# Reordering of the TensorE work inside each trip of the attention pipeline (masks, first, second and fifth turns, value products, first output-projection passes)

A Trainium2 kernel in raw Bass, reviewed for correctness before it was run.

## The reference

~~~python
import jax, jax.numpy as jnp
from jax import lax
import numpy as np
D_MODEL = 1024
BATCH = 1
SEQ = 512
DEPTH = 2
CTX_LEN = 256
GRID_W = 64
HEAD_DIM = 64
GLA_HEADS = 4
GLA_DK = 32
GLA_DV = 64
GLA_RANK = 16
GLA_TAU = 16.0
GLA_CHUNK = 64
NAT_HEADS = 4
NAT_WIN_ROWS = 8
NAT_WIN_COLS = 16
SWA_Q_HEADS = 8
SWA_KV_HEADS = 2
SWA_WINDOW = 128
SWA_BLOCK = SWA_WINDOW
ROPE_BASE = 10000.0
N_EXPERTS = 16
EXPERT_FF = 1024
CAPACITY_FACTOR = 2
NORM_EPS = 1e-6
GLA_WIDTH = GLA_HEADS * GLA_DV
NAT_WIDTH = NAT_HEADS * HEAD_DIM
SWA_WIDTH = SWA_Q_HEADS * HEAD_DIM
MIX_WIDTH = GLA_WIDTH + NAT_WIDTH + SWA_WIDTH
KV_WIDTHS = (GLA_HEADS * GLA_DK, GLA_WIDTH, GLA_RANK, GLA_RANK, NAT_WIDTH, NAT_WIDTH, SWA_KV_HEADS * HEAD_DIM, SWA_KV_HEADS * HEAD_DIM)
Q_WIDTHS = (GLA_HEADS * GLA_DK, GLA_WIDTH, NAT_WIDTH, SWA_WIDTH)
KV_WIDTH = sum(KV_WIDTHS)
IN_WIDTH = KV_WIDTH + sum(Q_WIDTHS)
kernel_name = 'hybrid_dit_gla_natten_swa_ecmoe'
def _split(a, widths):
    idx = np.cumsum(widths)[:-1].tolist()
    return jnp.split(a, idx, axis=-1)
def _heads(a, n):
    return a.reshape(a.shape[0], a.shape[1], n, -1)
def _flip(a):
    return jnp.flip(a, axis=1)
def rms_norm(x, gain):
    xf = x.astype(jnp.float32)
    y = xf * lax.rsqrt(jnp.mean(xf * xf, axis=-1, keepdims=True) + NORM_EPS)
    return (y * gain.astype(jnp.float32)).astype(x.dtype)
def modulate(x, shift, scale):
    return x * (1 + scale) + shift
def _rope_axis(x, pos):
    half = x.shape[-1] // 2
    freqs = ROPE_BASE ** (-jnp.arange(half, dtype=jnp.float32) / half)
    ang = pos.astype(jnp.float32)[:, None] * freqs
    cos = jnp.cos(ang)[:, None, :]
    sin = jnp.sin(ang)[:, None, :]
    xf = x.astype(jnp.float32)
    x1, x2 = xf[..., :half], xf[..., half:]
    return jnp.concatenate([x1 * cos - x2 * sin, x2 * cos + x1 * sin], axis=-1).astype(x.dtype)
def axial_rope(x):
    t = jnp.arange(x.shape[1])
    half = x.shape[-1] // 2
    return jnp.concatenate([_rope_axis(x[..., :half], t // GRID_W), _rope_axis(x[..., half:], t % GRID_W)], axis=-1)
def gla_log_decay(a_low, w_up, b_up):
    z = (a_low @ w_up + b_up).astype(jnp.float32)
    la = jax.nn.log_sigmoid(z) / GLA_TAU
    return la.reshape(la.shape[0], la.shape[1], GLA_HEADS, GLA_DK)
def gla_chunk_scan(q, k, v, log_a, s0):
    bsz, t, h, _ = q.shape
    nc = t // GLA_CHUNK
    def to_chunks(a):
        return a.reshape(bsz, nc, GLA_CHUNK, *a.shape[2:]).swapaxes(0, 1)
    causal = jnp.tril(jnp.ones((GLA_CHUNK, GLA_CHUNK), dtype=bool))[None, :, :, None, None]
    def step(state, inp):
        qc, kc, vc, lc = inp
        cum = jnp.cumsum(lc, axis=1)
        inter = jnp.einsum('bchk,bhkv->bchv', qc * jnp.exp(cum), state)
        diff = jnp.where(causal, cum[:, :, None] - cum[:, None, :], -jnp.inf)
        scores = jnp.einsum('bihk,bjhk,bijhk->bhij', qc, kc, jnp.exp(diff))
        intra = jnp.einsum('bhij,bjhv->bihv', scores, vc)
        last = cum[:, -1]
        state = jnp.exp(last)[..., None] * state + jnp.einsum('bjhk,bjhv->bhkv', kc * jnp.exp(last[:, None] - cum), vc)
        return state, inter + intra
    s_fin, o = lax.scan(step, s0, (to_chunks(q), to_chunks(k), to_chunks(v), to_chunks(log_a)))
    return o.swapaxes(0, 1).reshape(bsz, t, h, v.shape[-1]), s_fin
def gla_bidir(q, k, v, la_f, la_b, s0_f, s0_b):
    o_f, s_f = gla_chunk_scan(q, k, v, la_f, s0_f)
    o_b, s_b = gla_chunk_scan(_flip(q), _flip(k), _flip(v), _flip(la_b), s0_b)
    return o_f + _flip(o_b), s_f, s_b
def gla_final_state(k, v, log_a):
    cum = jnp.cumsum(log_a, axis=1)
    return jnp.einsum('bthk,bthv->bhkv', k * jnp.exp(cum[:, -1:] - cum), v)
def gla_group_out(o, gate, gain, dtype):
    o = rms_norm(o, gain)
    return (o.reshape(o.shape[0], o.shape[1], -1) * jax.nn.silu(gate.astype(jnp.float32))).astype(dtype)
def neighborhood_attention(q, k, v, k_ctx, v_ctx, rpb):
    bsz, s, h, d = q.shape
    rows = s // GRID_W
    wr = min(NAT_WIN_ROWS, rows)
    n_loc = wr * NAT_WIN_COLS
    qg = q.reshape(bsz, rows, GRID_W, h, d)
    kg = k.reshape(bsz, rows, GRID_W, h, d)
    vg = v.reshape(bsz, rows, GRID_W, h, d)
    cols = jnp.arange(GRID_W)
    col_start = jnp.clip(cols - NAT_WIN_COLS // 2, 0, GRID_W - NAT_WIN_COLS)
    col_idx = col_start[:, None] + jnp.arange(NAT_WIN_COLS)
    col_bias_idx = col_idx - cols[:, None] + NAT_WIN_COLS - 1
    scale = d ** -0.5
    def row_block(r):
        r_start = jnp.clip(r - wr // 2, 0, rows - wr)
        q_r = lax.dynamic_index_in_dim(qg, r, axis=1, keepdims=False)
        k_nb = lax.dynamic_slice_in_dim(kg, r_start, wr, axis=1)[:, :, col_idx]
        v_nb = lax.dynamic_slice_in_dim(vg, r_start, wr, axis=1)[:, :, col_idx]
        s_loc = jnp.einsum('bchd,brckhd->bhcrk', q_r, k_nb).astype(jnp.float32) * scale
        row_bias_idx = r_start + jnp.arange(wr) - r + NAT_WIN_ROWS - 1
        bias = rpb[:, row_bias_idx][:, :, col_bias_idx]
        s_loc = s_loc + bias.transpose(0, 2, 1, 3).astype(jnp.float32)[None]
        s_ctx = jnp.einsum('bchd,bmhd->bhcm', q_r, k_ctx).astype(jnp.float32) * scale
        logits = jnp.concatenate([s_loc.reshape(bsz, h, GRID_W, n_loc), s_ctx], axis=-1)
        p = jax.nn.softmax(logits, axis=-1).astype(v.dtype)
        p_loc = p[..., :n_loc].reshape(bsz, h, GRID_W, wr, NAT_WIN_COLS)
        return (jnp.einsum('bhcrk,brckhd->bchd', p_loc, v_nb)
                + jnp.einsum('bhcm,bmhd->bchd', p[..., n_loc:], v_ctx))
    out = lax.map(row_block, jnp.arange(rows))
    return out.transpose(1, 0, 2, 3, 4).reshape(bsz, s, h * d)
def sliding_window_attention(q, k, v, k_ctx, v_ctx, sink):
    bsz, s, hq, d = q.shape
    hkv = k.shape[2]
    g = hq // hkv
    nb = s // SWA_BLOCK
    n_loc = 3 * SWA_BLOCK
    m = k_ctx.shape[1]
    scale = d ** -0.5
    qb = q.reshape(bsz, nb, SWA_BLOCK, hkv, g, d)
    def band(a):
        ap = jnp.pad(a, ((0, 0), (SWA_BLOCK, SWA_BLOCK), (0, 0), (0, 0)))
        ab = ap.reshape(bsz, nb + 2, SWA_BLOCK, hkv, d)
        return jnp.concatenate([ab[:, :-2], ab[:, 1:-1], ab[:, 2:]], axis=2)
    kb, vb = band(k), band(v)
    blk = jnp.arange(nb)[:, None] * SWA_BLOCK
    q_pos = (blk + jnp.arange(SWA_BLOCK))[:, :, None]
    k_pos = (blk - SWA_BLOCK + jnp.arange(n_loc))[:, None, :]
    valid = (jnp.abs(k_pos - q_pos) <= SWA_WINDOW) & (k_pos >= 0) & (k_pos < s)
    s_loc = jnp.einsum('bnqhgd,bnkhd->bnhgqk', qb, kb).astype(jnp.float32) * scale
    s_loc = jnp.where(valid[None, :, None, None], s_loc, -jnp.inf)
    s_ctx = jnp.einsum('bnqhgd,bmhd->bnhgqm', qb, k_ctx).astype(jnp.float32) * scale
    sink_col = jnp.broadcast_to(sink.astype(jnp.float32).reshape(1, 1, hkv, g, 1, 1), (bsz, nb, hkv, g, SWA_BLOCK, 1))
    p = jax.nn.softmax(jnp.concatenate([s_loc, s_ctx, sink_col], axis=-1), axis=-1).astype(v.dtype)
    out = (jnp.einsum('bnhgqk,bnkhd->bnqhgd', p[..., :n_loc], vb)
           + jnp.einsum('bnhgqm,bmhd->bnqhgd', p[..., n_loc:n_loc + m], v_ctx))
    return out.reshape(bsz, s, hq * d)
def dense_ctx_attention(q, k, v, sink):
    bsz, m, hq, d = q.shape
    hkv = k.shape[2]
    g = hq // hkv
    n_keys = k.shape[1]
    qg = q.reshape(bsz, m, hkv, g, d)
    logits = jnp.einsum('bqhgd,bkhd->bhgqk', qg, k).astype(jnp.float32) * d ** -0.5
    if sink is not None:
        sink_col = jnp.broadcast_to(sink.astype(jnp.float32).reshape(1, hkv, g, 1, 1), (bsz, hkv, g, m, 1))
        logits = jnp.concatenate([logits, sink_col], axis=-1)
    p = jax.nn.softmax(logits, axis=-1)[..., :n_keys].astype(v.dtype)
    return jnp.einsum('bhgqk,bkhd->bqhgd', p, v).reshape(bsz, m, hq * d)
def token_mixers(h, hc, w_in, a_up, a_bias, gla_gain, rpb, sink, update_ctx):
    f32 = jnp.float32
    bsz = h.shape[0]
    (gk, gv, gaf, gab, nk, nv, sk, sv, gq, gg, nq, sq) = _split(h @ w_in, KV_WIDTHS + Q_WIDTHS)
    if update_ctx:
        (cgk, cgv, cgaf, cgab, cnk, cnv, csk, csv, cgq, cgg, cnq, csq) = _split(hc @ w_in, KV_WIDTHS + Q_WIDTHS)
    else:
        (cgk, cgv, cgaf, cgab, cnk, cnv, csk, csv) = _split(hc @ w_in[:, :KV_WIDTH], KV_WIDTHS)
    ck = _heads(cgk, GLA_HEADS).astype(f32)
    cv = _heads(cgv, GLA_HEADS).astype(f32)
    cla_f = gla_log_decay(cgaf, a_up[0], a_bias[0])
    cla_b = gla_log_decay(cgab, a_up[1], a_bias[1])
    if update_ctx:
        cq = _heads(cgq, GLA_HEADS).astype(f32) * GLA_DK ** -0.5
        zero = jnp.zeros((bsz, GLA_HEADS, GLA_DK, GLA_DV), f32)
        co, s_f, s_b = gla_bidir(cq, ck, cv, cla_f, cla_b, zero, zero)
    else:
        s_f = gla_final_state(ck, cv, cla_f)
        s_b = gla_final_state(_flip(ck), _flip(cv), _flip(cla_b))
    q = _heads(gq, GLA_HEADS).astype(f32) * GLA_DK ** -0.5
    k = _heads(gk, GLA_HEADS).astype(f32)
    v = _heads(gv, GLA_HEADS).astype(f32)
    la_f = gla_log_decay(gaf, a_up[0], a_bias[0])
    la_b = gla_log_decay(gab, a_up[1], a_bias[1])
    o, _, _ = gla_bidir(q, k, v, la_f, la_b, s_f, s_b)
    gla_lat = gla_group_out(o, gg, gla_gain, h.dtype)
    nk_c, nv_c = _heads(cnk, NAT_HEADS), _heads(cnv, NAT_HEADS)
    nat_lat = neighborhood_attention(_heads(nq, NAT_HEADS), _heads(nk, NAT_HEADS), _heads(nv, NAT_HEADS), nk_c, nv_c, rpb)
    sk_c, sv_c = _heads(csk, SWA_KV_HEADS), _heads(csv, SWA_KV_HEADS)
    swa_lat = sliding_window_attention(axial_rope(_heads(sq, SWA_Q_HEADS)), axial_rope(_heads(sk, SWA_KV_HEADS)),
                                       _heads(sv, SWA_KV_HEADS), sk_c, sv_c, sink)
    lat = jnp.concatenate([gla_lat, nat_lat, swa_lat], axis=-1)
    if not update_ctx:
        return lat, None
    ctx_out = jnp.concatenate([
        gla_group_out(co, cgg, gla_gain, hc.dtype),
        dense_ctx_attention(_heads(cnq, NAT_HEADS), nk_c, nv_c, None),
        dense_ctx_attention(_heads(csq, SWA_Q_HEADS), sk_c, sv_c, sink),
    ], axis=-1)
    return lat, ctx_out
def expert_choice_ffn(h, w_router, w_gate, w_up, w_down):
    bsz, n, _ = h.shape
    cap = CAPACITY_FACTOR * n // N_EXPERTS
    aff = jax.nn.softmax(jnp.einsum('bnd,de->bne', h, w_router).astype(jnp.float32), axis=-1)
    g, idx = lax.top_k(aff.transpose(0, 2, 1), cap)
    bidx = jnp.arange(bsz)[:, None, None]
    xs = h[bidx, idx]
    hid = jax.nn.silu(jnp.einsum('becd,edf->becf', xs, w_gate)) * jnp.einsum('becd,edf->becf', xs, w_up)
    y = jnp.einsum('becf,efd->becd', hid, w_down) * g[..., None].astype(h.dtype)
    return jnp.zeros_like(h).at[bidx, idx].add(y)
def setup_inputs(seed: int = 0) -> dict:
    key = jax.random.key(seed)
    ks = jax.random.split(key, 18)
    def nrm(k, shape, scale):
        return jax.random.normal(k, shape, jnp.float32) * scale
    return {
        'x': nrm(ks[0], (BATCH, SEQ, D_MODEL), 1.0),
        'c': nrm(ks[1], (BATCH, D_MODEL), 1.0),
        'ctx': nrm(ks[2], (BATCH, CTX_LEN, D_MODEL), 1.0),
        'c_ctx': nrm(ks[3], (D_MODEL,), 1.0),
        'w_mod': nrm(ks[4], (DEPTH, D_MODEL, 6 * D_MODEL), 0.5 * D_MODEL ** -0.5),
        'b_mod': nrm(ks[5], (DEPTH, 6 * D_MODEL), 0.02),
        'norm_gains': 1.0 + nrm(ks[6], (DEPTH, 4, D_MODEL), 0.05),
        'w_in': nrm(ks[7], (DEPTH, D_MODEL, IN_WIDTH), D_MODEL ** -0.5),
        'w_out': nrm(ks[8], (DEPTH, MIX_WIDTH, D_MODEL), MIX_WIDTH ** -0.5),
        'gla_a_up': nrm(ks[9], (DEPTH, 2, GLA_RANK, GLA_HEADS * GLA_DK), GLA_RANK ** -0.5),
        'gla_a_bias': 1.0 + nrm(ks[10], (DEPTH, 2, GLA_HEADS * GLA_DK), 0.5),
        'gla_norm': 1.0 + nrm(ks[11], (DEPTH, GLA_DV), 0.05),
        'nat_rpb': nrm(ks[12], (DEPTH, NAT_HEADS, 2 * NAT_WIN_ROWS - 1, 2 * NAT_WIN_COLS - 1), 0.02),
        'swa_sink': nrm(ks[13], (DEPTH, SWA_Q_HEADS), 0.5),
        'w_router': nrm(ks[14], (DEPTH, D_MODEL, N_EXPERTS), D_MODEL ** -0.5),
        'w_gate': nrm(ks[15], (DEPTH, N_EXPERTS, D_MODEL, EXPERT_FF), D_MODEL ** -0.5),
        'w_up': nrm(ks[16], (DEPTH, N_EXPERTS, D_MODEL, EXPERT_FF), D_MODEL ** -0.5),
        'w_down': nrm(ks[17], (DEPTH, N_EXPERTS, EXPERT_FF, D_MODEL), EXPERT_FF ** -0.5),
    }
def reference(x, c, ctx, c_ctx, w_mod, b_mod, norm_gains, w_in, w_out, gla_a_up, gla_a_bias, gla_norm,
              nat_rpb, swa_sink, w_router, w_gate, w_up, w_down):
    xc = ctx
    for l in range(DEPTH):
        update_ctx = l < DEPTH - 1
        mod = jax.nn.silu(c) @ w_mod[l] + b_mod[l]
        mod_c = jax.nn.silu(c_ctx) @ w_mod[l] + b_mod[l]
        sh_a, sc_a, gt_a, sh_f, sc_f, gt_f = jnp.split(mod[:, None, :], 6, axis=-1)
        csh_a, csc_a, cgt_a, csh_f, csc_f, cgt_f = jnp.split(mod_c, 6, axis=-1)
        g_pre_a, g_post_a, g_pre_f, g_post_f = norm_gains[l]
        h = modulate(rms_norm(x, g_pre_a), sh_a, sc_a)
        hc = modulate(rms_norm(xc, g_pre_a), csh_a, csc_a)
        mix, mix_c = token_mixers(h, hc, w_in[l], gla_a_up[l], gla_a_bias[l], gla_norm[l], nat_rpb[l], swa_sink[l], update_ctx)
        x = x + gt_a * rms_norm(mix @ w_out[l], g_post_a)
        if update_ctx:
            xc = xc + cgt_a * rms_norm(mix_c @ w_out[l], g_post_a)
        h = modulate(rms_norm(x, g_pre_f), sh_f, sc_f)
        x = x + gt_f * rms_norm(expert_choice_ffn(h, w_router[l], w_gate[l], w_up[l], w_down[l]), g_post_f)
        if update_ctx:
            hc = modulate(rms_norm(xc, g_pre_f), csh_f, csc_f)
            xc = xc + cgt_f * rms_norm(expert_choice_ffn(hc, w_router[l], w_gate[l], w_up[l], w_down[l]), g_post_f)
    return x
_drawn_inputs = setup_inputs
def setup_inputs(seed=0):
    import zlib
    import numpy as np
    out = dict(_drawn_inputs(seed))
    spreads = {}
    factors = {'nat_rpb': 8.0, 'swa_sink': 8.0}
    for name, (base, spread) in spreads.items():
        noise = np.random.default_rng([zlib.crc32(name.encode()), seed]).standard_normal(out[name].shape)
        drawn = base * np.exp(spread * noise) if base else spread * noise
        out[name] = __import__('jax').numpy.asarray(drawn.astype(out[name].dtype))
    for name, factor in factors.items():
        out[name] = (out[name] * factor).astype(out[name].dtype)
    return out
~~~

## The kernel before

This version passed the check below.

Parts that the change does not touch are left out, as marked.

~~~python
import concourse.bass as bass
from concourse import mybir
from contextlib import ExitStack
P = 128
D = 1024
KC = D // P
LAT, CTX = 512, 256
TOK = LAT + CTX
NLT, NCT = LAT // P, CTX // P
NT = NLT + NCT
DEPTH = 2
GRID_W = 64
NAT_H, SWA_H, GLA_H = 4, 8, 4
NAT_ROWS, NAT_COLS = 8, 16
WINDOW = 128
NAT_KEYS = 2 * P
NAT_AT = [0, 64, 192, 320, 384]
NAT_PARTS = [[(0, 0, 128), (192, 128, 64)], [(0, 64, 256)], [(0, 192, 256)], [(0, 320, 128), (192, 448, 64)]]
HD = 64
DK, DV = 32, 64
TAU = 16.0
NE = 16
PAIRS = NE // 2
CAP_L, CAP_C = 2 * LAT // NE, 2 * CTX // NE
EPS = 1e-6
NEG = -1e30
SCALE = HD ** -0.5
UNIT = 4096
RING = 4
MOD_UNITS, IN_UNITS, OUT_UNITS, FFN_UNITS = 12, 5, 2, 6 * NE
CW = CAP_L + CAP_C
SLOTS = 6
MORE = 8
MOD_EARLY = 4
CTX_PAIRS = NCT * (NAT_H + SWA_H) // 2
ATT_ENDS = [CTX_PAIRS // 2, CTX_PAIRS]
MOD_GLA = [[4, 5], [22, 23]]
MOD_ATT = list(range(6, 18))
MOD_ROUTE = list(range(18, 22))
MOD_GROUPS = [(0, 4), (4, 6), (6, 12), (12, 18), (18, 22), (22, 24)]
IN_AT = [MOD_EARLY, 0]
OUT_AT = [IN_AT[0] + IN_UNITS + len(MOD_GLA[0]) + len(MOD_ATT), 0]
FFN_AT = [OUT_AT[0] + OUT_UNITS + len(MOD_ROUTE), 0]
# ... lines 44 to 46 left out
N_UNITS = FFN_AT[1] + FFN_UNITS
FFN_TURN = [FFN_AT[0] % RING, (FFN_AT[1] - FFN_UNITS) % RING]
# ... lines 49 to 57 left out
SHIFT = 2 * max(n1 - n0 - 1 for n0, n1 in MOD_GROUPS)
# ... lines 59 to 65 left out
GK, GQ, NQ, NK, SK, SQ, AL = 0, 1, 2, 4, 6, 7, 11
NFM = 12
TM_GV, TM_NV, TM_SV, TM_GG = 0, 256, 512, 640
TMW = TM_GG + 256
C_ID, C_MF, C_MB, C_COS, C_SIN, C_ROT, C_HM, C_SUM = 0, 128, 256, 384, 896, 1408, 1536, 1540
CONSTS = C_SUM + NE
P_BMOD, P_GAIN, P_AUP, P_AB, P_GG, P_SINK = 0, 48, 80, 336, 338, 402
PARAMS = P_SINK + SWA_H
UPT = NAT_H + SWA_H
PER = {"z": 2, "z_out": 2, "softplus": 2, "scan": 12, "totc": 2, "ke_arg": 2, "ke_exp": 2, "ke": 2,
# ... lines 76 to 78 left out
       "logits": 1, "logit_sub": 1, "logit_exp": 1, "aff": 1, "affT": 1, "picked": 1, "vals": 1, "pickedT": 2, "ptok": 1, "comb": 1 + NLT, "acc": NCT + 1,
       "proj": 2 * NT + 29, "proj_out": 2 * NT + 29, "scores": NT, "masked": NT, "A": NT, "o": NT, "o_out": NT,
       "s": UPT * NT // 2, "max": UPT * NT // 2, "exp": UPT * NT, "den": SWA_H * NT // 2, "recip": UPT * NT // 2, "rwide": UPT * NT // 2,
       "turn0": UPT * NT // 2, "pt0": UPT * NT // 2, "pv": UPT * NT // 2, "mix": UPT * NT // 2, "bias": 16 * NAT_H * NLT // 4, "wo": NT, "x_mid": NT,
       "acc_zero": 1, "gather": 3 * PAIRS}
PASSES = {"xT": (2 * KC, 8 + KC, 4, 4 + KC),
# ... lines 85 to 94 left out
ACT_K, DVE_K = (1, 2, 3, 4), (0, 5, 6, 7)
def before(name, l, half):
    return sum(PASSES[name][:2 * l + (half == "f")])
def bass_hybrid_dit(nc, x_all, cvec, consts, band_d, iotarow_d, params_d, nat_bias, wstream, xkeep, xn_lat, xn_ctx, acc_lat, acc_ctx, out):
    f32 = mybir.dt.float32
    u32 = mybir.dt.uint32
    ALU = mybir.AluOpType
    ACT = mybir.ActivationFunctionType
    AX = mybir.AxisListType.X
    V, S, T = nc.vector, nc.scalar, nc.tensor
    ctx = ExitStack()
    with ctx:
        def sb(name, n, dt=f32):
            return ctx.enter_context(nc.sbuf_tensor(name, [P, n], dt))
# ... lines 109 to 121 left out
        ps = ctx.enter_context(nc.psum_tensor("ps", [P, 8 * 512], f32))
# ... lines 123 to 127 left out
        X = v3(big[:, 0:NT * D], NT)
        GROW = v3(big[:, NT * D:NT * D + 2 * D], 2)
        XN = v3(big[:, 8 * D:8 * D + NT * D], NT)
        FM = v3(big[:, 0:NFM * TOK], NFM)
        TM = v3(big[:, NFM * TOK:], NT)
        NV_LAST = FM[:, AL, 0:2 * P]
        hTv = v3(hT[:, :], KC)
        ACC = v3(hT[:, :], NT)
# ... lines 136 to 145 left out
        CUM = [w(0, TOK), w(TOK, TOK)]
        E = [w((2 + i) * TOK, TOK) for i in range(6)]
        STATE = [v3(w(8 * TOK + d * NT * 256, NT * 256), NT) for d in range(2)]
        GX = 8 * TOK + 2 * NT * 256
        KET = v3(w(GX, 12 * P), 12)
        ROT = glao[:, 0:512]
        A_SB = [w(GX, 512), w(GX + 1024, 512)]
        A_TMP = w(GX + 512, 512)
        KW = 5 * P
        PR = [w(KW * i, KW) for i in range(4)]
        PTP = [v3(w(4 * KW + 2 * KW * i, 2 * KW), 2) for i in range(2)]
        BIAS = [w(8 * KW + 384 * i, 384) for i in range(4)]
        RBC = [w(8 * KW + 1536 + P * i, P) for i in range(2)]
        AST = w(8960, 96)
        MODROW = w(9056, 512)
        GLA_ROW = hT[:, 0:512]
        RWIDE = [w(9568 + P * i, P) for i in range(2)]
        EYE8 = w(9824, P)
        BAND = w(4096, 3 * P)
        CS = w(0, 16)
        CTMP = w(16, 16)
# ... lines 167 to 171 left out
        AFM = sb("route_stats", 16)[:, :]
# ... lines 173 to 177 left out
        PT_L, PT_C = [take(512) for _ in range(2)], [take(256) for _ in range(2)]
        tokens_at = at[0]
        XST = take(KC * 2 * CW).rearrange("p (k e c) -> p k e c", k=KC, e=2)
        HT = v3(take(KC * CW), KC)
        HIDL, HIDC = take(512), take(512)
        SGL, SGC = glao[:, 0:512], glao[:, 512:1024]
        outputs_at = at[0]
        YL = [take(512) for _ in range(2)]
        context_at = at[0]
        YC = [take(512) for _ in range(2)]
        picked_at = at[0]
        take(2 * D)
        SQUARES, GAIN_X = w(tokens_at, D), w(tokens_at + D, D)
        GROW_F = [w(picked_at + D, D), w(picked_at, D)]
        RPART = w(outputs_at, TOK)
        COLS_L, PART, SROWS = v3(take(4 * PAIRS), 4), take(2), take(2 * NE)
        IOTAR = take(LAT)
        AFF = v3(take(2 * 80), 2)
        LOG = v3(take(NT * NE), NT)
        VALS = take(CAP_L)
        IDXW, VALW = take(P), take(P)
        IDXT, VALT, LATER, APART = take(48), take(48), take(NE), take(NE)
# ... lines 200 to 203 left out
        XS, XSC = XN[:, 0, :], XN[0:64, 1, :]
        HALF = UNIT // 2
        halves = [(a[:, 0:HALF], a[:, HALF:UNIT]) for a in slot] + [(hT[:, 4 * D:6 * D], w(context_at, HALF))]
        X_CTX = v3(hT[:, 0:NCT * D], NCT)
        NORM = [big[:, NT * D + t * P:NT * D + (t + 1) * P] for t in range(NLT)] + [hT[:, (NCT * KC + c) * P:(NCT * KC + c + 1) * P] for c in range(NCT)]
        sems = {}
        def sem(name):
            if name not in sems:
                sems[name] = ctx.enter_context(nc.semaphore(name))
# ... lines 213 to 240 left out
        def token_parts(l, kv):
            return [(0, LAT)] + ([(LAT, CTX)] if kv or l < DEPTH - 1 else [])
        def fm_items(l, unit):
            blocks = {0: [GK, AL, GQ, SK], 3: [SQ, SQ + 1, SQ + 2, SQ + 3], 4: [NK, NK + 1, NQ, NQ + 1]}[unit]
# ... lines 245 to 248 left out
        def units(l):
            out_ = []
            for ti, t in enumerate(tiles(l)):
                for kind, h in [("n", h) for h in range(NAT_H)] + [("s", h) for h in range(SWA_H)]:
                    out_.append((ti, t, kind, h))
            return out_
        def by_column(ap, packed):
            if packed:
                return ap.rearrange("p (c r) -> p c r", r=LAT // GRID_W)
            return ap.rearrange("p (r c) -> p c r", c=GRID_W)
        def values(kind, h, key, local):
            if kind == "s":
                return TM[:, key, TM_SV + (h % 2) * HD:TM_SV + (h % 2 + 1) * HD]
            if local and key == NLT:
                return NV_LAST[:, h * HD:(h + 1) * HD]
            return TM[:, key, TM_NV + h * HD:TM_NV + (h + 1) * HD]
        def local_keys(t):
            if t >= NLT:
                return 0, 0
            a, b = max(t - 1, 0), min(t + 2, NLT)
            return a * P, (b - a) * P
        def pairs(l):
            return len(units(l)) // 2
        def kind_of(l, p):
            t, kind, h = units(l)[2 * p][1:]
            return t, kind, h, NAT_KEYS if kind == "n" and t < NLT else local_keys(t)[1]
        def in_layer(l, p):
            return 0 <= p < pairs(l)
        def is_lat(l, p):
            return in_layer(l, p) and kind_of(l, p)[3] > 0
        def is_mid(l, p):
            return in_layer(l, p) and kind_of(l, p)[3] == 3 * P
        def lat_upto(l, p):
            return sum(is_lat(k, q) for k in range(l + 1) for q in range(pairs(k) if k < l else p + 1))
        def mid_upto(l, p):
            return sum(is_mid(k, q) for k in range(l + 1) for q in range(pairs(k) if k < l else p + 1))
        def head_scores(p, nl):
            s0 = 1536 * (p % 2)
            if not nl:
                return ps[:, s0:s0 + 1024].rearrange("p (j c) -> p j c", j=2)[:, :, 0:CTX]
            a = s0 + 384 - nl
            return ps[:, a:a + 2 * (512 + nl)].rearrange("p (j c) -> p j c", j=2)[:, :, 0:nl + CTX]
        def key_order(l, p):
            t, kind, h, nl = kind_of(l, p)
            loc = [t, t + 1] if kind == "n" else [local_keys(t)[0] // P + j for j in range(nl // P)]
            if not nl:
                loc = []
            return [loc + [NLT, NLT + 1], ([NLT + 1, NLT] + loc) if nl else [NLT, NLT + 1]]
        T4, T5, PV, RT = bank(6), v3(bank(7, 256), 2), bank(7, P, 256), bank(7, P, 384)
        def stats(p):
            at_ = 8960 + 16 * (p % 4)
            return {n: w(at_ + 2 * i, 2) for i, n in enumerate(("max", "neg", "sum", "sink", "den", "recip"))}
        STEPS = NT - 1
        F_ORD, B_ORD = [4, 5, 0, 1, 2, 3], [5, 4, 3, 2, 1, 0]
        ZERO_DMAS = 16 * NT
        C_ZERO, BAND_LO, ONES_SET = 1, 2, 3
        SUMMED = [NLT, NLT + 1, 1]
        def acc_total(l):
            return len(tiles(l)) * 2 * PAIRS
        COMB_BANKS = (7, 0, 1)
        X_BACK, ACC_READ, X_AGAIN, ACC_READ_CTX = (16, 64), 32, (48, 80), 48
        LAST_COMB, LAST_ACC = PER["comb"] + (PAIRS - 1) * 2 * NLT, PER["acc"] + (PAIRS - 1) * 2 * NLT
# ... lines 311 to 387 left out
        def _(pool):
# ... lines 389 to 404 left out
            for l in range(DEPTH):
# ... lines 406 to 418 left out
                def nat_bias_in(q):
                    t, kind, h, nl = kind_of(l, q)
                    for j in range(2):
                        n = h + j
                        pool.dma_start(BIAS[n % 4][:, 0:nl], nat_bias[l, t, n, :, 0:nl]).then_inc(sem(f"bias{n % 4}"), 16)
                nat = [q for q in range(pairs(l)) if kind_of(l, q)[1] == "n" and is_lat(l, q)]
                nt = width(l) // P
                pool.wait_ge(sem("o"), nt + l * PER["o"])
# ... lines 427 to 514 left out
        def _(act):
# ... lines 516 to 534 left out
            def x_ctx():
                for k in range(KC):
                    act.wait_ge(sem("xT"), 2 * k + 2)
                    S.activation(hTv[:, k, LAT:TOK], bank(2 * (k % 2) + 1, CTX), ACT.Copy).then_inc(sem("h_ctx"), 1)
            def h_ctx():
                act.wait_ge(sem("cols"), 2)
# ... lines 541 to 591 left out
            def attend(l):
                def exponential(q, j):
                    t, kind, h, nl = kind_of(l, q)
                    st = stats(q)
                    act.wait_ge(sem("max"), q + 1 + l * PER["max"])
                    if q >= 2:
                        act.wait_ge(sem("turn0"), q - 1 + l * PER["turn0"])
                        if is_lat(l, q - 2):
                            act.wait_ge(sem("turn1"), lat_upto(l, q - 2))
                        if is_mid(l, q - 2):
                            act.wait_ge(sem("pv"), q - 2 + l * PER["pv"])
                    S.activation(PR[2 * (q % 2) + j][:, 0:nl + CTX], head_scores(q, nl)[:, j, :], ACT.Exp, bias=st["neg"][:, j:j + 1], scale=SCALE,
                                 accum_out=st["sum"][:, j:j + 1]).then_inc(sem("exp"), 1)
                def second_turned(q):
# ... lines 606 to 609 left out
                for p in range(pairs(l) + 2):
                    if in_layer(l, p - 1):
                        exponential(p - 1, 0)
                    if is_lat(l, p - 2):
                        second_turned(p - 2)
                    if in_layer(l, p - 1):
                        exponential(p - 1, 1)
                        if kind_of(l, p - 1)[1] == "s":
                            st = stats(p - 1)
                            S.activation(st["sink"], st["sink"], ACT.Exp).then_inc(sem("den"), 1)
# ... lines 620 to 631 left out
            def post_att(l):
# ... lines 633 to 638 left out
                for i, t in enumerate(ts):
                    act.wait_ge(sem("wo"), i + 1 + l * PER["wo"])
                    square(ps[:, (i % 2) * D:(i % 2) * D + D], SQUARES, ss[:, t:t + 1], "psq")
                    if i == 2 and l < DEPTH - 1:
                        for k in range(KC // 2):
                            act.wait_ge(sem("xT"), k // 2 + 1 + before("xT", l, "f"))
                            last = h_part(k, 1, hTv[:, k, LAT:TOK], bank(4 + k // 2, CTX, k % 2 * CTX))
                        last.then_inc(sem("h_ctx"), 1)
                    if i == n - 1:
# ... lines 648 to 700 left out
            def ffn(l):
# ... lines 702 to 704 left out
                if ctx_too:
                    S.activation(RPART[:, LAT:TOK], bank(7, CTX), ACT.Copy)
                S.activation(RPART[:, 0:LAT], bank(6), ACT.Copy).then_inc(sem("router_sb"), 1)
                act.wait_ge(sem("logit_sub"), 1 + l * PER["logit_sub"])
# ... lines 709 to 852 left out
        def _(dve):
# ... lines 854 to 889 left out
            def gla_decay(l):
                p0 = l * PARAMS
                for d in range(2):
                    dve.wait_ge(sem("z"), d + 1 + l * PER["z"])
                    bias = prm[:, p0 + P_AB + d:p0 + P_AB + d + 1]
                    V.tensor_scalar(E[d][:, 0:LAT], bank(4 + d), bias, None, ALU.add)
                    V.tensor_scalar(E[d][:, LAT:TOK], bank(6 + d, CTX), bias, None, ALU.add).then_inc(sem("z_out"), 1)
                for d in range(2):
                    dve.wait_ge(sem("softplus"), d + 1 + l * PER["softplus"])
# ... lines 899 to 973 left out
            def gla_out(l):
# ... lines 975 to 979 left out
                for i in range(len(ts)):
# ... lines 981 to 983 left out
                    for d, (m, dst) in enumerate(((C_MF, A_SB[i % 2]), (C_MB, A_TMP))):
                        last = V.tensor_tensor(v3(dst, GLA_H), by_head[:, :, d * P:(d + 1) * P],
                                               cst[:, m:m + P].unsqueeze(1).broadcast_to([P, GLA_H, P]), ALU.mult)
                    last.then_inc(sem("masked"), 1)
                    dve.wait_ge(sem("masked"), i + 1 + l * PER["masked"])
                    V.tensor_tensor(A_SB[i % 2], A_SB[i % 2], A_TMP, ALU.add).then_inc(sem("A"), 1)
                    if i:
# ... lines 991 to 1002 left out
            def attend(l):
                def sinks(ap, h):
                    return ap.rearrange("p (z g) -> p g z", z=2)[:, h // 2, :]
                def maxima(p):
                    t, kind, h, nl = kind_of(l, p)
                    st = stats(p)
                    dve.wait_ge(sem("s"), p + 1 + l * PER["s"])
                    link(V.reduce_max(st["max"], head_scores(p, nl), AX))
                    if kind == "s":
                        link(V.scalar_tensor_tensor(st["neg"], st["max"], -SCALE, sinks(nsink[:, l * SWA_H:(l + 1) * SWA_H], h), ALU.mult, ALU.min))
                        p0 = l * PARAMS + P_SINK
# ... lines 1014 to 1016 left out
                def first_turned(q):
                    dve.wait_ge(sem("turn0"), q + 1 + l * PER["turn0"])
                    if q >= 2:
                        dve.wait_ge(sem("pv"), q - 1 + l * PER["pv"])
                    if is_lat(l, q):
                        V.tensor_copy(PTP[q % 2][:, 0, 0:512], T4).then_inc(sem("pt0"), 1)
                    else:
                        V.tensor_copy(PTP[q % 2][:, :, 0:CTX], v3(T4, 2)).then_inc(sem("pt0"), 1)
                def fifth_turned(q):
                    dve.wait_ge(sem("pv"), q + l * PER["pv"])
                    V.tensor_copy(PTP[q % 2][:, :, 512:KW], T5).then_inc(sem("pt5"), 1)
                def reciprocals(q):
                    st = stats(q)
                    dve.wait_ge(sem("exp"), 2 * q + 2 + l * PER["exp"])
                    den = st["sum"]
                    if kind_of(l, q)[1] == "s":
                        done = sum(kind_of(k, r)[1] == "s" for k in range(l + 1) for r in range(pairs(k) if k < l else q + 1))
                        dve.wait_ge(sem("den"), done)
                        link(V.tensor_tensor(st["den"], st["sum"], st["sink"], ALU.add))
                        den = st["den"]
                    V.reciprocal(st["recip"], den).then_inc(sem("recip"), 1)
                def mix(q):
                    t, kind, h, nl = kind_of(l, q)
                    dve.wait_ge(sem("pv"), q + 1 + l * PER["pv"])
                    r = RBC[q % 2]
                    link(V.tensor_copy(r, RT))
                    if kind == "n" and nl:
                        dst = by_column(hTv[:, 2 + h // 2, 0:LAT], False)[:, 16 * t:16 * (t + 1), :]
                        V.tensor_tensor(dst, by_column(PV, True), by_column(r, True), ALU.mult).then_inc(sem("mix"), 1)
                    else:
                        k = 2 + h // 2 if kind == "n" else 4 + h // 2
                        V.tensor_tensor(hTv[:, k, t * P:(t + 1) * P], PV, r, ALU.mult).then_inc(sem("mix"), 1)
                for p in range(pairs(l) + 4):
                    if is_mid(l, p - 3):
                        fifth_turned(p - 3)
                    if in_layer(l, p - 2):
                        first_turned(p - 2)
                    if in_layer(l, p - 4):
                        mix(p - 4)
                    if in_layer(l, p - 2):
                        reciprocals(p - 2)
                    if p < pairs(l):
# ... lines 1059 to 1072 left out
            def post_att(l):
# ... lines 1074 to 1083 left out
                for i, t in enumerate(ts):
# ... lines 1085 to 1097 left out
                    if i == 2 and l < DEPTH - 1:
                        for k in range(KC // 2, KC):
                            dve.wait_ge(sem("xT"), k // 2 + 1 + before("xT", l, "f"))
                            last = h_part(k, 1, hTv[:, k, LAT:TOK], bank(4 + k // 2, CTX, k % 2 * CTX))
                        last.then_inc(sem("h_t"), 1)
                    if i == n - 1:
# ... lines 1104 to 1116 left out
            def post_middle(l):
                def sums_ctx(c):
                    acc = v3(XN[:, NLT + c, :], 4)
                    V.tensor_tensor(acc, acc, v3(ps[:, 0:4 * 512], 4)[:, :, c * CTX:(c + 1) * CTX], ALU.add).then_inc(sem("acc"), 1)
                def new_x(i):
                    t = tiles(l)[i]
# ... lines 1123 to 1257 left out
            def ffn(l):
# ... lines 1259 to 1297 left out
                def closing(i, e):
                    dve.wait_ge(sem("table_in"), 32)
                    V.tensor_scalar(PT_L[0], IOTAR, IDXT[:, NE - 1:NE], None, ALU.is_equal)
                    V.tensor_scalar(PT_C[0], IOTAR[:, 0:CTX], IDXT[:, 32 + NE - 1:32 + NE], None, ALU.is_equal).then_inc(sem("ptok"), 1)
                    mod_cols(l + 1, 0)
                    dve.wait_ge(sem("silu_ctx"), i * 2 + (e + 1))
# ... lines 1304 to 1353 left out
        def _(pe):
# ... lines 1355 to 1366 left out
            def mod_cols(g, row, dst):
                n0, n1 = MOD_GROUPS[g]
                pe.wait_ge(sem("modrow_out"), g + 1)
                places = dst[:, 8 * n0:8 * n1].rearrange("p (i j w) -> p j i w", j=4, w=2)
                pick = cst[:, C_SUM:C_SUM + 2 * (n1 - n0)].rearrange("p (i w) -> p i w", w=2)
                for j in range(4):
                    last = T.matmul(places[:, j], row[:, j * P:(j + 1) * P], pick, start=True, stop=True)
                last.then_inc(sem("modcol"), 1)
            def turn_x():
# ... lines 1376 to 1440 left out
            def gla_z(l):
                pe.wait_ge(sem("proj_out"), n_items(l, 1) + l * PER["proj_out"])
                for d in range(2):
                    aup = prm[:, l * PARAMS + P_AUP + d * P:l * PARAMS + P_AUP + (d + 1) * P]
                    T.matmul(bank(4 + d), aup, FM[:, AL, 0:LAT], start=True, stop=True)
                    T.matmul(bank(6 + d, CTX), aup, FM[:, AL, LAT:TOK], start=True, stop=True).then_inc(sem("z"), 1)
            def gla_keys(l):
                pe.wait_ge(sem("ke"), 2 + l * PER["ke"])
# ... lines 1449 to 1469 left out
            def gla_out(l):
# ... lines 1471 to 1477 left out
                def scores(i):
                    if i:
                        pe.wait_ge(sem("masked"), i + l * PER["masked"])
                    c = slice(ts[i] * P, (ts[i] + 1) * P)
                    for d in range(2):
                        for h in range(GLA_H):
                            r = slice(DK * h, DK * h + DK)
                            last = T.matmul(bank(h, P, d * P), E[3 * d + 1][r, c], E[3 * d][r, c], start=True, stop=True)
                    last.then_inc(sem("scores"), 1)
                scores(0)
                for i, t in enumerate(ts):
                    c = slice(t * P, (t + 1) * P)
                    if i >= 2:
                        pe.wait_ge(sem("o_out"), i - 1 + l * PER["o_out"])
                    for d in range(2):
                        T.matmul(bank(6 + i % 2, 256), E[3 * d + 2][:, c], STATE[d][:, t, :], start=d == 0, stop=False)
                    if i == 0:
                        mod_cols((1, 5)[l], GLA_ROW, bank(5))
                    if i + 1 < len(ts):
                        scores(i + 1)
                    pe.wait_ge(sem("A"), i + 1 + l * PER["A"])
                    for h in range(GLA_H):
                        last = T.matmul(bank(6 + i % 2, DV, h * DV), A_SB[i % 2][:, h * P:(h + 1) * P], TM[:, t, TM_GV + h * DV:TM_GV + (h + 1) * DV],
                                        start=False, stop=h == GLA_H - 1)
                    last.then_inc(sem("o"), 1)
            def attend(l):
                pe.wait_ge(sem("pool_set"), BAND_LO)
                pe.wait_ge(sem("mod_out"), (2, 6)[l])
                def mods(p):
                    if l == 0 and p == ATT_ENDS[0] + 1:
                        mod_cols(2, MODROW, bank(2))
                    if l == 0 and p == ATT_ENDS[1]:
                        pe.wait_ge(sem("mod_out"), 3)
                        mod_cols(3, MODROW, bank(5))
                    if l == 0 and p < CTX_PAIRS:
                        mod_rows(MOD_ATT[p], bank(2 if p < ATT_ENDS[0] else 5))
                def operands(p):
                    t, kind, h, nl = kind_of(l, p)
                    qb, kb = (NQ + h // 2, NK + h // 2) if kind == "n" else (SQ + h // 2, SK)
                    head = [slice(HD * j, HD * j + HD) for j in range(2)]
                    return [FM[head[j], qb, t * P:(t + 1) * P] for j in range(2)], [FM[head[j], kb, :] for j in range(2)]
                def scores_local(p):
                    t, kind, h, nl = kind_of(l, p)
                    k0 = local_keys(t)[0]
                    q, k = operands(p)
                    both = head_scores(p, nl)
                    place = [both[:, 0, 0:nl], both[:, 1, CTX:CTX + nl]]
                    if kind == "n":
                        pe.wait_ge(sem("gla_ms"), 1 + l * PER["gla_ms"])
                        for j in range(2):
                            pe.wait_ge(sem(f"bias{(h + j) % 4}"), 16 * (t + 1) + l * PER["bias"])
                            T.matmul(place[j], EYE8, BIAS[(h + j) % 4][:, 0:nl], start=True, stop=False)
                    else:
                        off = P if t == 0 else 0
                        for j in range(2):
                            T.matmul(place[j], ident_lo, band_lo[:, off:off + nl], start=True, stop=False)
                    parts = NAT_PARTS[t] if kind == "n" else [(0, k0, nl)]
                    T.matmul(both[:, 0, nl + P:nl + CTX], q[0], k[0][:, LAT + P:TOK], start=True, stop=True).then_inc(sem("even_c1"), 1)
                    for at_, key, m in parts:
                        for j in (1, 0):
                            T.matmul(place[j][:, at_:at_ + m], q[j], k[j][:, key:key + m], start=False, stop=key == parts[-1][1])
                def scores_context(p):
                    nl = kind_of(l, p)[3]
                    q, k = operands(p)
                    both = head_scores(p, nl)
                    if nl:
                        T.matmul(both[:, 1, P:CTX], q[1], k[1][:, LAT:LAT + P], start=True, stop=True)
                        T.matmul(both[:, 0, nl:nl + P], q[0], k[0][:, LAT:LAT + P], start=True, stop=True)
                        pe.wait_ge(sem("even_c1"), lat_upto(l, p))
                        last = T.matmul(both[:, 1, 0:P], q[1], k[1][:, LAT + P:TOK], start=True, stop=True)
                    else:
                        for j in range(2):
                            last = T.matmul(both[:, j, :], q[j], k[j][:, LAT:TOK], start=True, stop=True)
                    last.then_inc(sem("s"), 1)
                def turn_first(q):
                    lat = is_lat(l, q)
                    pe.wait_ge(sem("exp"), 2 * q + (1 if lat else 2) + l * PER["exp"])
                    if q:
                        pe.wait_ge(sem("pt0"), q + l * PER["pt0"])
                    else:
                        pe.wait_ge(sem("o_out"), width(l) // P + l * PER["o_out"])
                    if is_lat(l, q - 1):
                        pe.wait_ge(sem("pt1"), lat_upto(l, q - 1))
                    for j in range(4):
                        src = PR[2 * (q % 2)][:, j * P:(j + 1) * P] if lat else PR[2 * (q % 2) + j // 2][:, (j % 2) * P:(j % 2 + 1) * P]
                        last = T.transpose(T4[:, j * P:(j + 1) * P], src, ident)
                    last.then_inc(sem("turn0"), 1)
                def turn_second(q):
                    pe.wait_ge(sem("exp"), 2 * q + 2 + l * PER["exp"])
                    pe.wait_ge(sem("pt0"), q + 1 + l * PER["pt0"])
                    for j in range(4):
                        last = T.transpose(T4[:, j * P:(j + 1) * P], PR[2 * (q % 2) + 1][:, j * P:(j + 1) * P], ident)
                    last.then_inc(sem("turn1"), 1)
                def bank7_free(q):
                    if q >= 3:
                        pe.wait_ge(sem("mix"), q - 2 + l * PER["mix"])
                        if is_mid(l, q - 2):
                            pe.wait_ge(sem("pt5"), mid_upto(l, q - 2))
                def turn_fifth(q):
                    pe.wait_ge(sem("exp"), 2 * q + 2 + l * PER["exp"])
                    for j in range(2):
                        T.transpose(T5[:, j, :], PR[2 * (q % 2) + j][:, 512:KW], ident)
                def products(q):
                    pe.wait_ge(sem("pt0"), q + 1 + l * PER["pt0"])
                    if is_lat(l, q):
                        pe.wait_ge(sem("pt1"), lat_upto(l, q))
                    if is_mid(l, q):
                        pe.wait_ge(sem("pt5"), mid_upto(l, q))
                    t, kind, h, nl = kind_of(l, q)
                    keys = key_order(l, q)
                    n = len(keys[0])
                    for j in range(n):
                        for i in range(2):
                            local = nl > 0 and (j < n - 2 if i == 0 else j >= 2)
                            T.matmul(PV[HD * i:HD * i + HD, :], values(kind, h + i, keys[i][j], local), PTP[q % 2][:, i, j * P:(j + 1) * P],
                                     start=j == 0, stop=j == n - 1)
                    pe.wait_ge(sem("rwide"), q + 1 + l * PER["rwide"])
                    T.transpose(RT, RWIDE[q % 2], ident).then_inc(sem("pv"), 1)
                def turn_gla():
                    nt = width(l) // P
                    pe.wait_ge(sem("gla_o"), 1 + l * PER["gla_o"])
                    for k in range(2):
                        for t in range(nt):
                            last = T.transpose(ps[:, k * TOK + t * P:k * TOK + (t + 1) * P], glao[:, t * 256 + k * P:t * 256 + (k + 1) * P], ident)
                    last.then_inc(sem("glaT"), 1)
                for p in range(pairs(l) + 3):
                    mods(p)
                    if in_layer(l, p - 2):
                        turn_first(p - 2)
                    if 2 <= p <= pairs(l):
                        pe.wait_ge(sem("exp"), 2 * (p - 1) + l * PER["exp"])
                    if l == 0 and p == CTX_PAIRS + 1:
                        pe.wait_ge(sem("mod_out"), 4)
                    if is_lat(l, p):
                        scores_local(p)
                    elif p == pairs(l):
                        turn_gla()
                    if p < pairs(l):
                        scores_context(p)
                    if is_lat(l, p - 2):
                        turn_second(p - 2)
                    if p == pairs(l) + 1:
                        w_out_first(l, 0, 4)
                    elif p == pairs(l) + 2:
                        w_out_first(l, 4, 8)
                    bank7_free(p - 2 + 1)
                    if is_mid(l, p - 2):
                        turn_fifth(p - 2)
                    if p >= 3:
                        products(p - 3)
            def gate_rows(l, half):
                n = 2 if l < DEPTH - 1 else 1
                if half == "a":
                    pe.wait_ge(sem("mix"), pairs(l) + l * PER["mix"])
                for wch in range(n):
                    pe.wait_ge(sem("gcol"), wch + 1 + before("gcol", l, half))
                    for k in range(KC):
                        b = (((4, 5), (6, 7)) if half == "a" else ((2, 3), (4, 6)))[wch][k // 4]
                        last = T.transpose(bank(b, P, k % 4 * P), gcol[:, 8 * wch + k:8 * wch + k + 1].broadcast_to([P, P]), ident)
                    last.then_inc(sem("grow"), 1)
            def w_out_pass(l, i, j, kc):
                t = tiles(l)[i]
                u = v3(ringv[:, lap(OUT_AT[l] + j)[0], :], KC)
                return T.matmul(bank(2 * (i % 2) + j), hTv[:, kc, t * P:(t + 1) * P], u[:, kc, :], start=kc == 0, stop=kc == KC - 1)
            def w_out_first(l, a, b):
                if a == 0:
                    pe.wait_ge(sem("glaT_out"), l + 1)
                    pe.wait_ge(sem("mix"), pairs(l) - 4 + l * PER["mix"])
                    arrived(OUT_AT[l])
                for n in range(a, b):
                    if n == KC:
                        arrived(OUT_AT[l] + 1)
                    last = w_out_pass(l, 0, n // KC, n % KC)
                if b == 2 * KC:
                    last.then_inc(sem("wo"), 1)
            def w_out(l):
                ctx_too = l < DEPTH - 1
                for i in range(1, len(tiles(l))):
                    if i >= 2:
                        pe.wait_ge(sem("y_used"), i - 1 + before("y_used", l, "a"))
                    for j in range(2):
                        for kc in range(KC):
                            last = w_out_pass(l, i, j, kc)
                    last.then_inc(sem("wo"), 1)
                    if i == 2 and ctx_too:
                        pe.wait_ge(sem("grow_out"), 1 + before("grow_out", l, "a"))
                        pe.wait_ge(sem("xn"), NCT + before("xn", l, "f"))
                        for k in range(KC):
                            for t in range(NCT):
                                last = T.transpose(bank(4 + k // 2, P, (NCT * (k % 2) + t) * P), XN[:, NLT + t, k * P:(k + 1) * P], ident)
                            if k % 2:
# ... lines 1669 to 1694 left out
            def route(l):
                for b, t0, n in ((6, 0, LAT), (7, LAT, CTX))[:2 if l < DEPTH - 1 else 1]:
                    for kc in range(KC):
                        j = kc % 4
# ... lines 1699 to 1723 left out
            def ffn(l):
# ... lines 1725 to 1748 left out
                def combine_ctx():
                    pe.wait_ge(sem("ptok"), 1)
                    pe.wait_ge(sem("yev_ctx"), 1)
                    for c in range(NCT):
                        for q in range(4):
                            r = slice(32 * q, 32 * q + 32)
                            last = T.matmul(bank(q, CTX, c * CTX), PT_C[0][r, c * P:(c + 1) * P], YC[1][r, 0:D // 4], start=True, stop=True)
                    last.then_inc(sem("comb"), 1)
                def turn_hidden(i, e):
# ... lines 1758 to 1766 left out
                def expert(i, e, first, last_pair):
# ... lines 1768 to 1770 left out
                    elif not first and not ctx_too:
                        pe.wait_ge(sem("acc"), i * per + l * PER["acc"])
                    def place(j):
                        return home(l, j if ctx_too else laps(l, SLOTS * (2 * i + e) + j)[0])
                    gate_up = [place(j) for j in range(4)]
                    down = [[v3(a, 2) for a in place(4 + j)] for j in range(2)]
                    def used(j):
                        return ffn_used[j] if ctx_too else unit_used(l, 2 * i + e, j)[0]
# ... lines 1779 to 2073 left out
def kernel(**inputs):
# ... lines 2075 to 2081 left out
    for name in ("x_all", "cvec", "consts", "band", "iotarow", "params", "nat_bias", "wstream"):
        v = np.ascontiguousarray(laid[name])
        arrays[f"in_{name}"] = v
        args.append(nc.dram_tensor(f"in_{name}", v.shape, mb.dt.from_np(v.dtype), kind="ExternalInput").ap())
    args.append(nc.dram_tensor("x_kept", (TOK, D), mb.dt.float32).ap())
    args.append(nc.dram_tensor("xn_lat", (LAT, D), mb.dt.float32).ap())
    args.append(nc.dram_tensor("xn_ctx", (CTX, D), mb.dt.float32).ap())
    args.append(nc.dram_tensor("acc_lat", (2 * LAT, D // 2), mb.dt.float32).ap())
    args.append(nc.dram_tensor("acc_ctx", (4 * CTX, D // 4), mb.dt.float32).ap())
    args.append(nc.dram_tensor("out_x", (LAT, D), mb.dt.float32, kind="ExternalOutput").ap())
# ... lines 2092 to 2095 left out
~~~

## The change

The TensorE loop of `attend` is rescheduled so that it spends less time waiting. The mask and bias matmuls of pair p are split out of `scores_local` into `masked`, which runs ahead of `turn_first(p - 2)`. The value products of pair p - 3 move up to directly after the new scores, ahead of the second and fifth turns of pair p - 2 and of the output-projection passes. The work per pair stays the same and only its order on the engine changes.

~~~diff
--- before.py
+++ after.py
@@ -1515,14 +1515,15 @@
                     t, kind, h, nl = kind_of(l, p)
                     qb, kb = (NQ + h // 2, NK + h // 2) if kind == "n" else (SQ + h // 2, SK)
                     head = [slice(HD * j, HD * j + HD) for j in range(2)]
                     return [FM[head[j], qb, t * P:(t + 1) * P] for j in range(2)], [FM[head[j], kb, :] for j in range(2)]
-                def scores_local(p):
+                def places(p):
+                    nl = kind_of(l, p)[3]
+                    both = head_scores(p, nl)
+                    return both, [both[:, 0, 0:nl], both[:, 1, CTX:CTX + nl]]
+                def masked(p):
                     t, kind, h, nl = kind_of(l, p)
-                    k0 = local_keys(t)[0]
-                    q, k = operands(p)
-                    both = head_scores(p, nl)
-                    place = [both[:, 0, 0:nl], both[:, 1, CTX:CTX + nl]]
+                    place = places(p)[1]
                     if kind == "n":
                         pe.wait_ge(sem("gla_ms"), 1 + l * PER["gla_ms"])
                         for j in range(2):
                             pe.wait_ge(sem(f"bias{(h + j) % 4}"), 16 * (t + 1) + l * PER["bias"])
@@ -1530,8 +1531,13 @@
                     else:
                         off = P if t == 0 else 0
                         for j in range(2):
                             T.matmul(place[j], ident_lo, band_lo[:, off:off + nl], start=True, stop=False)
+                def scores_local(p):
+                    t, kind, h, nl = kind_of(l, p)
+                    k0 = local_keys(t)[0]
+                    q, k = operands(p)
+                    both, place = places(p)
                     parts = NAT_PARTS[t] if kind == "n" else [(0, k0, nl)]
                     T.matmul(both[:, 0, nl + P:nl + CTX], q[0], k[0][:, LAT + P:TOK], start=True, stop=True).then_inc(sem("even_c1"), 1)
                     for at_, key, m in parts:
                         for j in (1, 0):
@@ -1601,31 +1607,33 @@
                             last = T.transpose(ps[:, k * TOK + t * P:k * TOK + (t + 1) * P], glao[:, t * 256 + k * P:t * 256 + (k + 1) * P], ident)
                     last.then_inc(sem("glaT"), 1)
                 for p in range(pairs(l) + 3):
                     mods(p)
-                    if in_layer(l, p - 2):
-                        turn_first(p - 2)
                     if 2 <= p <= pairs(l):
                         pe.wait_ge(sem("exp"), 2 * (p - 1) + l * PER["exp"])
                     if l == 0 and p == CTX_PAIRS + 1:
                         pe.wait_ge(sem("mod_out"), 4)
+                    if is_lat(l, p):
+                        masked(p)
+                    if in_layer(l, p - 2):
+                        turn_first(p - 2)
                     if is_lat(l, p):
                         scores_local(p)
                     elif p == pairs(l):
                         turn_gla()
                     if p < pairs(l):
                         scores_context(p)
+                    bank7_free(p - 2 + 1)
+                    if p >= 3:
+                        products(p - 3)
                     if is_lat(l, p - 2):
                         turn_second(p - 2)
+                    if is_mid(l, p - 2):
+                        turn_fifth(p - 2)
                     if p == pairs(l) + 1:
                         w_out_first(l, 0, 4)
                     elif p == pairs(l) + 2:
                         w_out_first(l, 4, 8)
-                    bank7_free(p - 2 + 1)
-                    if is_mid(l, p - 2):
-                        turn_fifth(p - 2)
-                    if p >= 3:
-                        products(p - 3)
             def gate_rows(l, half):
                 n = 2 if l < DEPTH - 1 else 1
                 if half == "a":
                     pe.wait_ge(sem("mix"), pairs(l) + l * PER["mix"])
~~~

## The check

The check is the build for the chip, then a run in the instruction-level simulator with its race detector on. The run must end, and the outputs must be finite and agree with the reference within bounds. The ways it can end:

A. it passes
B. a data race: two accesses to the same memory (SBUF, PSUM or DRAM) that nothing orders, a PSUM bank conflict among them
C. a semaphore race: a wait that different increments can meet, or an increment or clear that is not ordered with a wait and can change what the wait sees
D. deadlock or hang: instructions wait on each other for ever, whether the build finds the cycle, the simulator stops, or the run times out
E. NaN or inf turns up in an output or on the way
F. wrong values: finite, but they differ from the reference by more than the check allows
G. a read of memory that was never written or still holds another tile's data, or an access out of bounds
H. the build refuses the kernel: no space, an operand or instruction that the hardware rules do not allow, or a check of the builder such as low-precision accumulation
I. the chip stops the program with an error

## The review, before the run

**Mask matmuls moved up.** `masked(p)` writes the score banks that pair p - 2 used (0-2 or 3-5). The wait `sem("exp"), 2 * (p - 1)` moved up with it, so both exponentials of p - 2 have finished reading. `maxima(p - 2)` comes earlier still. Safe.

**Open accumulation across `turn_first`.** The mask starts a group with `start=True`, then `turn_first` writes T4 in bank 6, then `scores_local` adds with `start=False`. Bank 6 is not a score bank, so no written bits are cleared. The order of starts inside the score banks is unchanged. Safe.

**Mod columns.** Bank 5 is protected by `mod_out` 4 at p = 13, now ahead of `turn_first(11)`. This would deadlock only if VectorE made that increment after `first_turned(11)`. PE issues those columns in trip 12, so VectorE most likely takes them in its own trip 12. Those lines are not shown. Small risk.

**Waits of the moved products.** In trip p, `products(p - 3)` needs `pt0`, `pt1`, `pt5` and `rwide` of p - 3. All of these follow from PE work of trip p - 1. `bank7_free(p - 1)` needs `mix(p - 4)`, whose VectorE trip needs only `turn_first(p - 2)`, already issued. No cycle found.

**T4 and PTP.** `turn_second(q)` still waits for `pt0`, and `turn_first(q + 1)` for `pt1`. `first_turned(q)` waits for `products(q - 2)`. Safe.

**Output-projection passes.** They use bank 0 after `glaT_out`. Moving them behind the products is harmless.

**T5, the least trustworthy place.** `turn_fifth(q)` has no `then_inc`. Its reader, `fifth_turned(q)` on VectorE, waits only on `dve.wait_ge(sem("pv"), q + l * PER["pv"])`, which means `products(q - 1)` has finished.

In the old trip p = q + 2 the order was `turn_fifth(q)`, then `products(q - 1)`. PE completes matmuls in order, so `pv >= q` also proved that T5 was written. In the new trip the order is `products(q - 1)`, `turn_second(q)`, `turn_fifth(q)`. Now `pv >= q` is reached before `turn_fifth(q)` starts.

With the context tiles first in layer 0, the mid pairs are 20-23 and 26-29. For q = 20, PE trip 22 raises `pv` to 20 with `products(19)`, then issues four T4 transposes and only then the two T5 transposes. VectorE's trip 23 opens with `fifth_turned(20)`. Its preceding visible waits, such as `s >= 23` in `maxima(22)`, concern earlier PE work. Nothing visible orders the T5 write before the T5 read, so the copy can take old bank-7 contents or overlap the write.

**Two more orders lost by the same move:**
- The PR buffers. `exponential(q, j)` protects the tail columns 512:640 of the mid pair q - 2 with `act.wait_ge(sem("pv"), q - 2 + ...)`, that is `products(q - 3)`. In trip q that now precedes `turn_fifth(q - 2)`, which reads those columns. The `turn1` wait does not help, because `turn_second(q - 2)` also precedes the fifth turn. When pair q is also mid, ACT writes all 640 columns, so a write can meet an unfinished read.
- Bank 7. `mix(p - 3)` reads PV and RT once `products(p - 3)` has incremented `pv`, and PE may then be writing T5 in the same bank. `bank7_free(p - 1)` covers only `mix(p - 4)`. The Trainium skill (PSUM — Partial Sum Buffer) says two engines in one bank and quadrant collide even at different columns.

**Uninitialised read?** The GLA output matmuls wrote columns 0:256 of bank 7 earlier, so a premature T5 read finds finite old data. NaN and never-written reports are unlikely. Wrong attention values would follow, but the race detector should stop the run first.

**Shapes and build.** Operands are unchanged, and `places` returns the same slices as before.

Chances: A 3%, B 89%, C 1%, D 3%, E 0.5%, F 2%, G 0.5%, H 0.5%, I 0.5%.

Forecast: B

## The result

The version failed with a data race.

~~~text
PsumBankConflict: PSUM bank conflict (core 0): DVE READ(ps) and the earlier PE WRITE(ps) both use PSUM bank 7, partitions 0-31, and nothing orders them: the earlier instruction is PE instruction #1007 and engine DVE is only synchronized with PE instructions through #1001. Two engines may not access one 2048-byte PSUM bank within the same 32-partition quadrant at the same time, reads included and whether or not their bytes overlap (here partitions 0-127 on PE and 0-127 on DVE): the bank is one single-ported RAM per partition and the hardware does not arbitrate. On trn2 the NEFF runs to completion and NRT reports TRAINIUM_NC_ERROR_TYPE_PSUM_COLLISION (NRT_EXEC_COMPLETED_WITH_ERR, code 1004), a colliding read can return corrupted data and a colliding Activation or DVE write is mostly dropped; measured for every pairing of a PE write, an Activation read or write and a DVE read or write in one block, clean across quadrants and across banks. Order the two with a semaphore wait, or put them on different banks. (neuron-cc's scheduler fences such pairs, in a pass concourse does not run; Tile serializes the accesses to each PSUM bank.)
Prior Instruction I-6111 :  PE Matmult out=[dt.float32@ps_set+3712:[[4096, 128], [1, 128]]] in=[dt.float32@cst_set:[[1556, 128], [1, 128]], dt.float32@work_set+1152:[[10752, 128], [1, 128]]] start_tensor_calc=True stop_tensor_calc=True is_transpose=True tile_size=(128, 128) tile_position=(0, 0) 
Current Instruction I-3267 : DVE TensorCopy wait:S[pv]>=20 out=[dt.float32@work_set+3072:[[10752, 128], [640, 2], [1, 128]]] in=[dt.float32@ps_set+3584:[[4096, 128], [1, 256]]]  update:S[pt5]++1
~~~

## The repair

A later version passed the same check. Against the failing version:

~~~diff
--- before.py
+++ after.py
@@ -1617,24 +1617,24 @@
                     if in_layer(l, p - 2):
                         turn_first(p - 2)
                     if is_lat(l, p):
                         scores_local(p)
                     elif p == pairs(l):
                         turn_gla()
                     if p < pairs(l):
                         scores_context(p)
                     bank7_free(p - 2 + 1)
+                    if is_mid(l, p - 2):
+                        turn_fifth(p - 2)
                     if p >= 3:
                         products(p - 3)
                     if is_lat(l, p - 2):
                         turn_second(p - 2)
-                    if is_mid(l, p - 2):
-                        turn_fifth(p - 2)
                     if p == pairs(l) + 1:
                         w_out_first(l, 0, 4)
                     elif p == pairs(l) + 2:
                         w_out_first(l, 4, 8)
             def gate_rows(l, half):
                 n = 2 if l < DEPTH - 1 else 1
                 if half == "a":
                     pe.wait_ge(sem("mix"), pairs(l) + l * PER["mix"])
                 for wch in range(n):
~~~

## Which parts matter

Each of these was run through the same check:

- only the part of the repair at lines 1626 to 1626 (from `if p >= 3:`) of the failing version: failed with a data race, as before
- only the part of the repair at lines 1630 to 1631 (from `if is_mid(l, p - 2):`) of the failing version: gave wrong values ("output 0 (1, 512, 1024): relative error 4.620e-01 (under 2e-2 is asked for); farthest at (0, 141, 86): 2.9017210006713867 for -3.2464962005615234")

## Why

**The broken order.** T5 is columns 0:256 of bank 7. `turn_fifth(q)` writes it on PE with two transposes and no `then_inc`. `fifth_turned(q)` reads it on VectorE behind a single wait, `dve.wait_ge(sem("pv"), q + l * PER["pv"])`. `products(q - 1)` raises `pv` to that value. The wait therefore covers T5 only if `turn_fifth(q)` stands before `products(q - 1)` in PE program order. The Trainium skill (TensorE: Matmul & The Clock Gate) says matmuls complete in program order, so that position is enough.

Before the change, PE trip q + 2 ran `turn_fifth(p - 2)` and then `products(p - 3)`. The change moved the products up, and the order became `products(p - 3)`, `turn_second(p - 2)`, `turn_fifth(p - 2)`. `pv` now reaches q before T5 is written.

**The message, counted out.**
- The VectorE copy waits `S[pv]>=20`. `PER["pv"]` is 36, so this is layer 0 with q = 20. It reads `ps_set+3584` (bank 7) and updates `pt5`, so it is `fifth_turned(20)`.
- The two context tiles give 12 pairs and latent tile 0 gives pairs 12-17. In tile 1, pairs 18-19 are neighborhood pairs, so pair 20 is the first mid pair.
- The PE instruction is a transpose into `ps_set+3712`, which is `T5[:, 1, :]`. It reads `work_set+1152`, which is `PR[1][:, 512:KW]`. That is the second transpose of `turn_fifth(20)`.
- VectorE is synchronized "through #1001" and the writer is "#1007". This fits #1001 as the last transpose of `products(19)`, which increments `pv`, then four transposes of `turn_second(20)`, then two of `turn_fifth(20)`.

**The repair.** It puts `turn_fifth(p - 2)` back between `bank7_free(p - 2 + 1)` and `products(p - 3)`. `pv` again implies that T5 is written. This is a cure, since the read now has a real predecessor and nothing was merely hidden from the detector.

Both edits of the repair are needed:
- With only the insertion before `if p >= 3:`, the late call stays, so T5 is written a second time after `pv`. That run raced as before.
- With only the deletion, no fifth turn writes T5, yet `fifth_turned` still copies from it. That run gave wrong values, relative error 4.620e-01.

**Lines not at fault.** These stay in the passing version: the split of `masked` from `scores_local`, `turn_first` after the masks, the products ahead of `turn_second`, and `w_out_first` at the end of the trip.

**Not settled by the runs.** By reading the code, the late fifth turn also lost one other order, while a second one that the review names was kept:
- Kept: `mix(q - 1)` waits only for `pv` to reach q, but VectorE runs `first_turned(q + 1)` before it in the same trip. That call waits for the `turn0` of `turn_first(q + 1)`, which PE runs one trip after `turn_fifth(q)`. Each mid pair is followed by another pair of its layer, so this wait is always there.
- Lost: `exponential(q + 2, 0)` may overwrite `PR` columns 512:640 behind `pv >= q`, before `turn_fifth(q)` has read them. For j = 1, ScalarE calls `second_turned(q + 1)` in between, whose lines are left out. This matters where pair q + 2 is also mid.

The same edit restores the `PR` order. The tool message shows one conflict, and no run isolates this order.

## On a chip

It could do harm on a chip: the Trainium skill (PSUM — Partial Sum Buffer) says that a PE write meeting a VectorE read in one bank and quadrant raises a collision error, and the reader mostly gets wrong data. Even without an overlap in time, the code lets the copy run before the transposes and take old bank 7 contents, while a late VectorE could still get the right values. No chip run is shown.

## The review in hindsight

The forecast was right, and the review named the exact pair of instructions. The deciding step was to see that "`turn_fifth(q)` has no `then_inc`" and to ask what its reader waits on. That led to "In the new trip the order is `products(q - 1)`, `turn_second(q)`, `turn_fifth(q)`."

It worked the case with q = 20, the pair in the tool message. The four T4 and two T5 transposes it counted fit the gap between #1001 and #1007.

Of its two further lost orders, the one on `PR` agrees with the code for j = 0 but was not separately shown by a run. The one on `mix` does not hold: `first_turned(q + 1)` stands before `mix(q - 1)` on VectorE and waits for a `turn0` that PE raises after `turn_fifth(q)`. Its view that a premature T5 read would find finite old data fits the run without any fifth turn, which ended in finite wrong values.

## What to carry to other kernels

When work is reordered on one engine, list every instruction that carries no semaphore of its own and find which later increment its readers rely on. Moving that increment ahead of the silent instruction breaks the reader, although no wait or count has changed, unless another wait orders the two; look for one among the earlier waits on the reader's engine. Check by PSUM bank as well as by bytes, since another engine may be reading different columns of the same bank. If a call is moved back as a repair, make sure the old call is removed too: with both calls left in, this kernel raced as before.
